# A change to a kernel

A Trainium2 kernel in Tile for eight cores. Each change is traced through the code before it is run; then its result is given, and at the end why.

## The inputs

From the reference program:

~~~python
D_MODEL = 1024
BATCH = 1
SEQ = 256
DEPTH = 2
ROPE_THETA = 10000.0
NORM_EPS = 1e-6
Q_BLOCK = 128
A_HEADS = 8
A_NOPE = 64
A_ROPE = 32
A_KV_RANK = 128
A_V_DIM = 64
A_SCALE = (A_NOPE + A_ROPE) ** -0.5
IDX_HEADS = 8
IDX_DIM = 64
TOPK_MAX = 256
B_HEADS = 4
B_QK_DIM = 64
B_V_DIM = 2 * B_QK_DIM
C_HEADS = 16
C_GROUPS = 4
C_HPG = C_HEADS // C_GROUPS
C_DIM = 64
CMP_LEN = 32
CMP_STRIDE = 16
CMP_HIDDEN = 128
SEL_BLOCK = 64
SEL_TOPN = 16
WINDOW = 512
C_Q_BLOCK = 16
D_FF = -(-8 * D_MODEL // (3 * 256)) * 256
EVEN_SPLITS = [A_HEADS * A_NOPE, A_HEADS * A_ROPE, A_KV_RANK, A_ROPE, IDX_HEADS * IDX_DIM, IDX_DIM, IDX_HEADS,
               B_HEADS * 2 * B_QK_DIM, B_HEADS * 2 * B_QK_DIM, B_HEADS * B_V_DIM]
EVEN_IN = sum(EVEN_SPLITS)
ODD_SPLITS = [C_HEADS * C_DIM] + [C_GROUPS * C_DIM] * 6 + [C_HEADS * 3]
ODD_IN = sum(ODD_SPLITS)
kernel_name = 'hybrid_dsa_diff_nsa_trunk'
_drawn_inputs = setup_float32
def setup_float32(seed: int = 0) -> dict:
    key = jax.random.key(0)
    k = jax.random.split(key, 19)
    n_even = (DEPTH + 1) // 2
    n_odd = DEPTH // 2
    out_gain = (2 * DEPTH) ** -0.5
    return {
        'x': jax.random.normal(k[0], (BATCH, SEQ, D_MODEL), jnp.float32),
        'norm_mix': _gain(k[1], (DEPTH, D_MODEL)),
        'norm_ffn': _gain(k[2], (DEPTH, D_MODEL)),
        'norm_final': _gain(k[3], (D_MODEL,)),
        'ev_w_in': _w(k[4], (n_even, D_MODEL, EVEN_IN), D_MODEL),
        'ev_kv_gain': _gain(k[5], (n_even, A_KV_RANK)),
        'ev_w_uk': _w(k[6], (n_even, A_HEADS, A_NOPE, A_KV_RANK), A_KV_RANK),
        'ev_w_uv': _w(k[7], (n_even, A_HEADS, A_KV_RANK, A_V_DIM), A_KV_RANK),
        'ev_lambda': 0.1 * jax.random.normal(k[8], (n_even, 4, B_QK_DIM), jnp.float32),
        'ev_subln': _gain(k[9], (n_even, B_V_DIM)),
        'ev_w_out': _w(k[10], (n_even, D_MODEL, D_MODEL), D_MODEL, out_gain),
        'od_w_in': _w(k[11], (n_odd, D_MODEL, ODD_IN), D_MODEL),
        'od_cmp_pe': 0.1 * jax.random.normal(k[12], (n_odd, 2, CMP_LEN, C_DIM), jnp.float32),
        'od_cmp_w1': _w(k[13], (n_odd, 2, CMP_LEN * C_DIM, CMP_HIDDEN), CMP_LEN * C_DIM),
        'od_cmp_w2': _w(k[14], (n_odd, 2, CMP_HIDDEN, C_DIM), CMP_HIDDEN),
        'od_w_out': _w(k[15], (n_odd, D_MODEL, D_MODEL), D_MODEL, out_gain),
        'ffn_w_gate': _w(k[16], (DEPTH, D_MODEL, D_FF), D_MODEL),
        'ffn_w_up': _w(k[17], (DEPTH, D_MODEL, D_FF), D_MODEL),
        'ffn_w_down': _w(k[18], (DEPTH, D_FF, D_MODEL), D_FF, out_gain),
    }
def setup_float32(seed=0):
    import zlib
    import numpy as np
    out = dict(_drawn_inputs(seed))
    spreads = {}
    factors = {'norm_mix': 3.728,
     'norm_ffn': 4.942,
     'norm_final': 9.046,
     'ev_kv_gain': 8.0,
     'ev_subln': 8.0,
     'od_cmp_pe': 14.114}
    for name, (base, spread) in spreads.items():
        noise = np.random.default_rng([zlib.crc32(name.encode()), seed]).standard_normal(out[name].shape)
        drawn = base * np.exp(spread * noise) if base else spread * noise
        out[name] = __import__('jax').numpy.asarray(drawn.astype(out[name].dtype))
    for name, factor in factors.items():
        out[name] = (out[name] * factor).astype(out[name].dtype)
    return out
def setup_inputs():
    return {k: jnp.asarray(v).astype(jnp.bfloat16) for k, v in setup_float32(0).items()}
~~~

## The kernel

This version passes the check below. Parts that the changes do not touch are left out, as marked.

~~~python
import math
from contextlib import ExitStack
import ml_dtypes
import numpy as np
from concourse import bass, mybir
from concourse.masks import make_identity
F32 = mybir.dt.float32
BF = mybir.dt.bfloat16
ALU = mybir.AluOpType
ACTF = mybir.ActivationFunctionType
AX = mybir.AxisListType
G8 = [list(range(8))]
HALF = (0, 1)
# ... lines 14 to 30 left out
def _tables():
# ... lines 32 to 40 left out
    valid = ((np.arange(2)[None, :] * 128 + p[:, None]) >= 31).astype(np.float32)
# ... lines 42 to 51 left out
    cmt = np.zeros((128, 256), np.float32)
    cmt[:15] = np.where(ok, 0.0, NEG)
    cmq = np.zeros((128, 2, 16), np.float32)
# ... lines 55 to 69 left out
def _body(tc, ins, outs):
    nc = tc.nc
    out = outs[0]
    V, S, G, PE, SY = nc.vector, nc.scalar, nc.gpsimd, nc.tensor, nc.sync
# ... lines 74 to 78 left out
    with tc.sbuf_pool(name="sb", bufs=1) as pool, \
# ... lines 80 to 83 left out
        def sb(shape, dt, name, tag=None, bufs=1):
            if tag is None:
                return pool.tile(shape, dt, name=name)
            return pool.tile(shape, dt, name=name, tag=tag, bufs=bufs)
# ... lines 88 to 92 left out
        pm, pt, pa = ps_of(pmm, "mm"), ps_of(ptr, "tr"), ps_of(pacc, "acc")
        def mm(o, l, r, start=True, stop=True):
            PE.matmul(o, l, r, start=start, stop=stop, skip_group_check=True)
# ... lines 96 to 102 left out
        def exchange(dsts, srcs, **how):
            cc, sent = group["cc"], []
            for d, f in zip(dsts, srcs):
                src, sem = f(), next(group["sems"])
                sent.append((sem, cc.remote_dma_broadcast_einops(d, src, remote_sem=sem, **how), d))
            for sem, n, d in sent:
                cc.wait_inc(sem, n, acquire=[d])
        AG = dict(repeat="R p f -> S p R f")
        A2A = dict(rearrange="R p S f -> S p R f")
# ... lines 112 to 117 left out
        got = {n: [sb([128, 8, 128], BF, f"{n}a{t}") for t in HALF] for n in ("x1", "rd0", "x2", "o1", "x3", "rd1", "x4")}
        both = lambda *names: [a[:] for n in names for a in got[n]]
        ppid = PE.partition_id()
        hoff = (ppid % 2) * 128
        spid = S.partition_id()
        S.preload_act_table(ACTF.Exp)
        x_own = sb([64, 1024], BF, "x_own")
        x_tok = sb([128, 2, 1024], BF, "x_tok")
        xr = ins["x"][0].rearrange("(t p) f -> p t f", p=128)
        gl = sb([40, 128], BF, "gl")
        wev = ins["ev_w_in"][0].rearrange("(k p) n -> p k n", p=128)
        wX = sb([128, 8, 584], BF, "wX")
        SY.dma_start(out=x_tok[:, 0, :], in_=xr[:, 0, :])
        S.dma_start(out=x_own[0:32, :], in_=ins["x"][0, bass.ds(spid * 32, 32), :])
        SY.dma_start(out=gl[0:16, :], in_=ins["norm_mix"].rearrange("l (k p) -> (l k) p", p=128))
        SY.dma_start(out=x_tok[:, 1, :], in_=xr[:, 1, :])
        for i in range(2):
            SY.dma_start(out=wX[:, 4 * i:4 * i + 4, :], in_=wev[:, 4 * i:4 * i + 4, 928:1512])
        SY.dma_start(out=gl[16:32, :], in_=ins["norm_ffn"].rearrange("l (k p) -> (l k) p", p=128))
        SY.dma_start(out=gl[32:40, :], in_=ins["norm_final"].rearrange("(k p) -> k p", p=128))
        tab = sb([128, 626], F32, "tab")
        SY.dma_start(out=tab[:], in_=d_static[:, :])
        pid = SY.partition_id()
        hb = pid // 2
        SY.dma_start(out=x_own[32:64, :], in_=ins["x"][0, bass.ds(pid * 32, 32), :])
        pcf = sb([128, 320], F32, "pcf")
        SY.dma_start(out=pcf[:], in_=d_pc[bass.ds(pid, 1), :, :].rearrange("a p f -> p (a f)"))
        pcb = sb([128, 384], BF, "pcb")
        SY.dma_start(out=pcb[:], in_=d_pcb[bass.ds(pid, 1), :, :].rearrange("a p f -> p (a f)"))
        wq = sb([128, 8, 96], BF, "wq")
        SY.dma_start(out=wq[:, :, 0:64], in_=wev[:, :, bass.ds(pid * 64, 64)])
        SY.dma_start(out=wq[:, :, 64:96], in_=wev[:, :, bass.ds(pid * 32 + 512, 32)])
        wK = sb([128, 8, 160], BF, "wK")
        SY.dma_start(out=wK[:], in_=wev[:, :, 768:928])
        wukb = sb([64, 128], BF, "wukb")
        SY.dma_start(out=wukb[:], in_=ins["ev_w_uk"][0, bass.ds(pid, 1)].rearrange("h d c -> (h d) c"))
        kvg = sb([32, 128], BF, "kvg")
        SY.dma_start(out=kvg[:], in_=ins["ev_kv_gain"][0:1, :].to_broadcast([32, 128]))
        wB = sb([128, 8, 384], BF, "wB")
        for i, o in enumerate((1512, 2024, 2536)):
            SY.dma_start(out=wB[:, :, i * 128:(i + 1) * 128], in_=wev[:, :, bass.ds(hb * 128 + o, 128)])
        sbt = sb([128, 672], BF, "sbt")
        SY.dma_start(out=sbt[:], in_=d_sbf[:, :])
        slg = sb([128, 128], BF, "slg")
        SY.dma_start(out=slg[:], in_=ins["ev_subln"][0:1, :].to_broadcast([128, 128]))
        lamb = sb([128, 256], BF, "lamb")
        SY.dma_start(out=lamb[:], in_=ins["ev_lambda"].rearrange("a i d -> a (i d)").to_broadcast([128, 256]))
        wuv = sb([128, 8, 64], BF, "wuv")
        SY.dma_start(out=wuv[:], in_=ins["ev_w_uv"][0].rearrange("h c d -> c h d"))
        xoc = sb([128, 2, 128], BF, "xoc")
        SY.dma_start(out=xoc[:], in_=xr[:, :, bass.ds(pid * 128, 128)])
        def load_ffn(l):
            wgu = sb([128, 8, 704], BF, f"wgu{l}", "wgu")
            wg, wu = wgu[:, :, 0:352], wgu[:, :, 352:704]
            SY.dma_start(out=wg, in_=ins["ffn_w_gate"][l].rearrange("(k p) n -> p k n", p=128))
            SY.dma_start(out=wu, in_=ins["ffn_w_up"][l].rearrange("(k p) n -> p k n", p=128))
            wd = sb([128, 3, 1024], BF, f"wd{l}", "wd")
            def load_down():
                SY.dma_start(out=wd[:, 0:2, :], in_=ins["ffn_w_down"][l, 0:256, :].rearrange("(k p) n -> p k n", p=128))
                SY.dma_start(out=wd[0:96, 2, :], in_=ins["ffn_w_down"][l, 256:352, :])
            return wg, wu, wd, load_down
        idb = sb([128, 128], BF, "idb")
        make_identity(nc, idb[:])
        idf = sb([128, 128], F32, "idf")
        make_identity(nc, idf[:])
        mhalf = sb([128, 4], F32, "mhalf")
        G.memset(mhalf[:], -0.5)
        onesb = sb([128, 1], BF, "onesb")
        G.memset(onesb[:], 1.0)
        biasA = sb([64, 256], BF, "biasA")
        G.memset(biasA[:], 0.0)
        zw = sb([128, 512], BF, "zw")
        V.memset(zw[:], 0.0)
        sendQ = sb([128, 8, 32], F32, "sendQ")
# ... lines 192 to 209 stand in the diff
        esel = tab[:, 384:416]
        iwm = tab[:, 416:432].rearrange("p (r h) -> p r h", r=2)
        valid = tab[:, 432:434]
        esel4 = tab[:, 434:562]
        eselg = tab[:, 562:626].rearrange("p (g q) -> p g q", g=2)
        trib, triT, r4b, cmt = sbt[:, 0:128], sbt[:, 128:256], sbt[0:64, 256:384], sbt[:, 384:640]
        cmq = sbt[:, 640:672].rearrange("p (t n) -> p t n", t=2)
# ... lines 217 to 221 left out
        def warm(n):
            pw = pt([128, 512], "pw")
            for _ in range(n):
                mm(pw[:], zw[:, 0:128], zw[:])
        def rsqrt_col(dst, ss, n, eng=V):
            shp = list(dst.shape)
            tmp = pool.tile([128, shp[1]], F32, name=f"rs{cnt[0]}")
            cnt[0] += 1
            eng.tensor_scalar(tmp[0:shp[0]], ss, 1.0 / n, EPS, ALU.mult, ALU.add)
            G.tensor_tensor(dst, tmp[0:shp[0]], mhalf[0:shp[0], 0:shp[1]], ALU.pow)
# ... lines 232 to 236 left out
        warm(3)
        pgT = pa([128, 40], "pgT", BF)
        PE.transpose(pgT[:, 0:16], gl[0:16, :], idb[0:16, 0:16])
# ... lines 240 to 244 left out
        for t in HALF:
            S.activation(junk[:], x_tok[:, t, :], ACTF.Square, accum_out=ssx[:, t:t + 1])
        xhi = sb([128, 8, 256], BF, "xhi")
        xlo = sb([128, 8, 256], BF, "xlo")
        pxs = [pm([128, 2, 256], "px", BF) for _ in range(4)]
        pxo = pa([128, 8, 32], "pxo", BF)
        def px_half(t):
            for k in range(8):
                PE.transpose(pxs[k % 4][:, k // 4, t * 128:(t + 1) * 128], x_tok[:, t, k * 128:(k + 1) * 128], idb[:])
        px_half(0)
        for k in range(8):
            PE.transpose(pxo[:, k, :], x_own[0:32, k * 128:(k + 1) * 128], idb[0:32, 0:32])
# ... lines 257 to 259 left out
        V.tensor_tensor(xof[:], pxo[:], gT[:, 0:8].unsqueeze(2).to_broadcast([128, 8, 32]), ALU.mult)
        G.tensor_copy(xoh[:, :, 0, :], xof[:])
        G.tensor_tensor(xoh[:, :, 1, :], xof[:], xoh[:, :, 0, :], ALU.subtract)
        xohf = xoh[:].rearrange("p k a q -> p k (a q)")
        for k in range(8):
            px = pxs[k % 4][:, k // 4, :]
            S.activation(xhi[:, k, :], px, ACTF.Copy, scale=gT[:, k:k + 1])
            V.scalar_tensor_tensor(xlo[:, k, :], px, gT[:, k:k + 1], xhi[:, k, :], ALU.mult, ALU.subtract)
        rsqrt_col(rx[:, 0:2], ssx[:, 0:2], 1024.0, G)
        warm(5)
        pIQ = pa([128, 336], "pIQ")
        pIK = [pa([128, 64], "pIK"), pt([128, 64], "pIK")]
        pw = pt([128, 512], "pw")
# ... lines 273 to 290 left out
        rope_parts(v4(uq[:]), v4(vq[:]), v4(pIQ[:, 0:256]), co64.unsqueeze(1).to_broadcast([128, 4, 64]),
                   so64.unsqueeze(1).to_broadcast([128, 4, 64]), 32, V)
        yiw = sb([128, 8], F32, "yiw")
        G.memset(yiw[0:64], 0.0)
# ... lines 295 to 350 left out
        S.activation(rel[:, 1, :], prs[1][:], ACTF.Relu)
        V.tensor_scalar(rel[:, 0, :], prs[0][:], 0.0, None, ALU.max)
        pg2 = pt([128, 40], "pg2", BF)
        PE.transpose(pg2[:], gl[:], idb[0:40, 0:40])
        pKo = pm([64, 160], "pKo")
        for k in range(8):
            mm(pKo[:], xohf[:, k, :], wK[:, k, :], start=(k == 0), stop=(k == 7))
        psc = pa([64, 128], "psc")
        for r in (1, 0):
            for h in HALF:
                mm(psc[h * 32:h * 32 + 32, :], ew[:, r, :], rel[:, r, h * 128:(h + 1) * 128], start=(r == 1), stop=(r == 0))
        yK = sb([64, 160], F32, "yK")
        S.activation(yK[:], pKo[:], ACTF.Copy, scale=rx[0:64, 2:3])
        S.copy(gT[:, 16:40], pg2[:, 16:40])
# ... lines 365 to 367 left out
        V.tensor_tensor(sc[:], psc[:], cown2, ALU.add)
# ... lines 369 to 382 left out
        vBr = sb([128, 3, 128], F32, "vBr")
        def brope(i, c, s, eng):
            u, v, y = (v4(a[:, i], 2) for a in (uB, vBr, yB))
            return [lambda: eng.tensor_tensor(u, y, c, ALU.mult),
                    lambda: eng.tensor_tensor(v[:, :, 0:32], y[:, :, 32:64], s[:, :, 0:32], ALU.mult),
                    lambda: eng.tensor_tensor(v[:, :, 32:64], y[:, :, 0:32], s[:, :, 32:64], ALU.mult),
                    lambda: eng.tensor_tensor(vBr[:, i], vBr[:, i], uB[:, i], ALU.add)]
        pBq = pm([128, 128], "pBq")
        def bq(ks):
            for k in ks:
                mm(pBq[:], xhi[:, k, bass.ds(hoff, 128)], wB[:, k, 0:128], start=(k == 0), stop=False)
                mm(pBq[:], xlo[:, k, bass.ds(hoff, 128)], wB[:, k, 0:128], start=False, stop=(k == 7))
        pk32 = pa([32, 160], "pk32")
        mm(pk32[:], esel[0:64, :], yK[:])
        pqn = pt([64, 256], "pqn")
        for t in range(2):
            PE.transpose(pqn[:, t * 128:(t + 1) * 128], yq[:, t, 0:64], idf[:])
        pqr = pt([32, 256], "pqr")
        for t in range(2):
            PE.transpose(pqr[:, t * 128:(t + 1) * 128], vQ[:, t, :], idf[:])
        bq(range(0, 4))
        yk32 = sb([32, 160], F32, "yk32")
        S.copy(yk32[:], pk32[:])
        ssc = sb([32, 1], F32, "ssc")
        S.activation(junk[0:32, 0:128], yk32[:, 0:128], ACTF.Square, accum_out=ssc[:])
        qTn = sb([64, 256], F32, "qTn")
        S.copy(qTn[:], pqn[:])
        S.copy(sendR[:], pqr[:].rearrange("p (s f) -> p s f", s=8))
# ... lines 411 to 413 left out
        rope_parts(v4(kro[:], 1), v4(krt[:], 1), v4(yk32[:, 128:160], 1), co32[0:32].unsqueeze(1), so32[0:32].unsqueeze(1), 16, G)
        rsqrt_col(rc[:], ssc[:], 128.0, G)
        G.tensor_tensor(kro[:], kro[:], krt[:], ALU.add)
        ckg = sb([32, 128], F32, "ckg")
        topk(range(0, 2), [lambda: None, lambda: None, lambda: V.tensor_tensor(ckg[:], yk32[:, 0:128], kvg[:], ALU.mult)])
        pql = pm([128, 256], "pql")
# ... lines 420 to 422 left out
        S.activation(ckv[:], ckg[:], ACTF.Copy, scale=rc[:])
        S.copy(sendQ[:], pql[:].rearrange("p (s f) -> p s f", s=8))
        pkT = pt([128, 64], "pkT")
        PE.transpose(pkT[:, 0:32], ckv[:], idf[0:32, 0:32])
        PE.transpose(pkT[0:32, 32:64], kro[:], idf[0:32, 0:32])
        S.activation(yB[:, 2, :], pBq[:], ACTF.Copy, scale=rxh[:])
        S.copy(sendK[:], pkT[:, 0:32])
        S.copy(sendL[:], pkT[0:32, 32:64])
        lam_init = 0.8 - 0.6 * math.exp(0.0)
        lp = sb([128, 2, 64], F32, "lp")
        lv = lamb[:].rearrange("p (a b d) -> p a b d", a=2, b=2)
        G.tensor_tensor(lp[:], lv[:, :, 0, :], lv[:, :, 1, :], ALU.mult)
        exchange([recvR[:], recvQ[:]], [lambda: sendR[:], lambda: sendQ[:]], **A2A)
        exchange([recvK[:], recvL[:]], [lambda: sendK[:], lambda: sendL[:]], **AG)
        wo0 = sb([128, 8, 128], BF, "wo0")
        G.memset(wo0[0:1, 0, 0:1], 0.0)
# ... lines 439 to 444 stand in the diff
            S.activation(junk[:, 0:64], lp[:, i, :], ACTF.Copy, accum_out=ls[:, i:i + 1])
        S.activation(le[:], ls[:], ACTF.Exp)
        pBk = [pm([128, 128], "pBk") for _ in range(2)]
        for t in HALF:
            for k in range(8):
                mm(pBk[t][:], xhi[:, k, t * 128:(t + 1) * 128], wB[:, k, 128:256], start=(k == 0), stop=False)
                mm(pBk[t][:], xlo[:, k, t * 128:(t + 1) * 128], wB[:, k, 128:256], start=False, stop=(k == 7))
            S.activation(yB[:, t, :], pBk[t][:], ACTF.Copy, scale=rx[:, t:t + 1])
        topk(range(2, 4))
        topk(range(4, 8), brope(2, ch64.unsqueeze(1).to_broadcast([128, 2, 64]), sh64.unsqueeze(1).to_broadcast([128, 2, 64]), V))
        for f in brope(0, cos64[:, 0:1, :].to_broadcast([128, 2, 64]), sin64[:, 0:1, :].to_broadcast([128, 2, 64]), G):
            f()
        nlam = sb([128, 1], F32, "nlam")
        G.tensor_tensor(nlam[:], le[:, 1:2], le[:, 0:1], ALU.subtract)
        G.tensor_scalar(nlam[:], nlam[:], -lam_init, 0.0, ALU.add, ALU.add)
        slgf = sb([128, 128], F32, "slgf")
        G.tensor_scalar(slgf[:], slg[:], 1.0 - lam_init, 0.0, ALU.mult, ALU.add)
        def fold(w, gcol, eng, ks=range(8)):
            for k in ks:
                if eng is V:
                    V.tensor_scalar(w[:, k, :], w[:, k, :], gT[:, gcol + k:gcol + k + 1], None, ALU.mult)
                else:
                    G.tensor_scalar(w[:, k, :], w[:, k, :], gT[:, gcol + k:gcol + k + 1], 1.0, ALU.mult, ALU.mult)
        fold(ffw0[0], 16, G)
        kr = brope(1, cos64[:, 1:2, :].to_broadcast([128, 2, 64]), sin64[:, 1:2, :].to_broadcast([128, 2, 64]), V)
        mhi = m8[32:64].rearrange("p a b -> p (a b)")
        mrev = bass.AP(tensor=mhi.tensor, offset=mhi.offset + 63, ap=[list(mhi.ap[0]), [-1, 64]])
# ... lines 472 to 477 left out
        V.tensor_reduce(mb[:, 0:1], mb[:], axis=AX.X, op=ALU.min)
        kr[2]()
        for h in HALF:
            V.tensor_scalar(thr[h * 32:h * 32 + 32], mb[:, 0:1], -1.0e29, None, ALU.max)
        kr[3]()
        for h in HALF:
# ... lines 484 to 486 left out
        denA, mxA, nmA, rA = (sb([128, 2], F32, n) for n in ("denA", "mxA", "nmA", "rA"))
        pA = [sb([128, 256], BF, f"pA{r}") for r in range(2)]
        qlT = recvQ[:].rearrange("p h q -> p (h q)")
        qrT = recvR[:].rearrange("p h q -> p (h q)")
        def bv(t):
            ps = pm([128, 128], "pBv")
# ... lines 493 to 504 stand in the diff
            mm(ps[:], qlT[:, r * 128:(r + 1) * 128], recvK[:], start=True, stop=False)
# ... lines 506 to 511 stand in the diff
        ckvT = sb([128, 256], F32, "ckvT")
        S.copy(ckvT[:].rearrange("p (r q) -> p r q", r=8), recvK[:])
        kbT = sb([128, 256], F32, "kbT")
        S.copy(kbT[:], pkb[:])
        for r in range(2):
            mm(sA[r][:], r4b, biasA[:], start=False, stop=True)
        sB = [pm([128, 256], "sB") for _ in range(2)]
        for m in range(2):
            mm(sB[m][:], qbT[m * 64:(m + 1) * 64, :], kbT[m * 64:(m + 1) * 64, :], start=True, stop=False)
            mm(sB[m][:], idb[:], cbh, start=False, stop=True)
        pck = pt([128, 2, 128], "pck")
        for t in range(2):
            PE.transpose(pck[:, t, :], ckvT[:, t * 128:(t + 1) * 128], idf[:])
        denB, mxB, nmB, rB = (sb([128, 2], F32, n) for n in ("denB", "mxB", "nmB", "rB"))
        pB = [sb([128, 256], BF, f"pB{m}") for m in range(2)]
        pps = [pt([128, 2, 128], "ppT", BF) for _ in range(2)]
        pTa = sb([128, 2, 2, 128], BF, "pTa")
        ckvb = sb([128, 2, 128], BF, "ckvb")
        for r in range(2):
            V.reduce_max(mxA[:, r:r + 1], sA[r][:], axis=AX.X)
            V.tensor_scalar(nmA[:, r:r + 1], mxA[:, r:r + 1], -SC, None, ALU.mult)
            S.activation(pA[r][:], sA[r][:], ACTF.Exp, scale=SC, bias=nmA[:, r:r + 1], accum_out=denA[:, r:r + 1])
        for m in range(2):
            V.reduce_max(mxB[:, m:m + 1], sB[m][:], axis=AX.X)
            V.tensor_scalar(nmB[:, m:m + 1], mxB[:, m:m + 1], -0.125, None, ALU.mult)
            S.activation(pB[m][:], sB[m][:], ACTF.Exp, scale=0.125, bias=nmB[:, m:m + 1], accum_out=denB[:, m:m + 1])
            V.reciprocal(rA[:, m:m + 1], denA[:, m:m + 1])
            V.tensor_scalar(pA[m][:], pA[m][:], rA[:, m:m + 1], None, ALU.mult)
            for kt in range(2):
# ... lines 541 to 546 stand in the diff
        pTb = sb([128, 2, 2, 128], BF, "pTb")
        for m in range(2):
            for kt in range(2):
                PE.transpose(pbt[m][:, kt, :], pB[m][:, kt * 128:(kt + 1) * 128], idb[:])
        pol = pm([128, 256], "pol")
        for r in range(2):
            for kt in range(2):
                mm(pol[:, r * 128:(r + 1) * 128], ckvb[:, kt, :], pTa[:, r, kt, :], start=(kt == 0), stop=(kt == 1))
        S.copy(pTb[:, 0], pbt[0][:])
        V.tensor_copy(pTb[:, 1], pbt[1][:])
        pob = pm([128, 2, 128], "pob")
        for m in (1, 0):
            for kt in range(2):
                mm(pob[:, m], pTb[:, m, kt, :], vB[:, kt, :], start=(kt == 0), stop=(kt == 1))
        olT = sb([128, 256], BF, "olT")
        S.copy(olT[:], pol[:])
# ... lines 563 to 568 left out
        V.scalar_tensor_tensor(ob[:], pob[:, 0], rB[:, 0:1], ob1[:], ALU.mult, ALU.add)
        poa = pm([128, 4, 32], "poa")
        for h in range(8):
            mm(poa[(h % 2) * 64:(h % 2) * 64 + 64, h // 2, :], wuv[:, h, :], olT[:, h * 32:(h + 1) * 32])
        oaT = sb([128, 4, 32], BF, "oaT")
        S.copy(oaT[:], poa[:])
        warm(4)
# ... lines 576 to 581 stand in the diff
            V.tensor_tensor(obg[:], ob[:], slgf[:], ALU.mult)
            obn = sb([128, 128], BF, "obn")
            V.tensor_scalar(obn[:], obg[:], rb[:], None, ALU.mult)
            pobT = pt([128, 128], "pobT", BF)
            PE.transpose(pobT[:], obn[:], idb[:])
            obT = sb([128, 128], BF, "obT")
            V.tensor_copy(obT[:], pobT[:])
            return obT[:]
        exchange([oaAll[:], obAll[:]], [lambda: oaT[:].rearrange("p a f -> p (a f)"), ob_part], **AG)
        pxr = pt([128, 256], "pxr", BF)
        for t in range(2):
            PE.transpose(pxr[:, t * 128:(t + 1) * 128], xoc[:, t, :], idb[:])
        xo = sb([128, 256], F32, "xo")
        S.copy(xo[:], pxr[:])
        oav = oaAll[:].rearrange("p r (a f) -> p r a f", a=4)
        fold(ffw0[1], 16, V)
        def share(name, part):
            xa = got[name]
            xf = [sb([128, 128], F32, f"{name}{t}") for t in HALF]
            def src(t):
                def f():
                    ps, res = part(t)
                    xb = sb([128, 128], BF, f"{name}b{t}")
                    V.tensor_tensor(xb[:], ps, res, ALU.add)
                    V.tensor_tensor(xf[t][:], ps, res, ALU.add)
                    return xb[:]
                return f
            exchange([a[:] for a in xa], [src(t) for t in HALF], **AG)
            return xf, xa
        def squares(name, xa, t):
            sq = sb([128, 8, 128], BF, f"{name}sq{t}", "sq", 2)
            V.tensor_tensor(sq[:, 0:5], xa[t][:, 0:5], xa[t][:, 0:5], ALU.mult)
            S.activation(sq[:, 5:8], xa[t][:, 5:8], ACTF.Square)
            return sq
        def row_rstd(name, sq, t):
            ps = pt([128, 1], f"{name}ss")
            for k in range(8):
                mm(ps[:], sq[:, k, :], onesb[:], start=(k == 0), stop=(k == 7))
            r = sb([128, 1], F32, f"{name}r{t}")
            rsqrt_col(r[:], ps[:], 1024.0)
            return r
        def ffn(l, xa, w, xres, fill, loads):
            wg, wu, wd = w[0:3]
            loads()
            sq = [squares(f"f{l}", xa, t) for t in HALF]
            pg, pu, r = [], [], []
            def up(t, ww, name):
                ps = pm([128, 352], name)
                for k in range(8):
                    mm(ps[:], xa[t][:, k, :], ww[:, k, :], start=(k == 0), stop=(k == 7))
                return ps
            acts = [sb([128, 352], BF, f"a{l}{t}", "aa", 2) for t in HALF]
            actT = [sb([128, 3, 128], BF, f"actT{l}{t}", f"actT{t}") for t in HALF]
            def act(t):
                sg = sb([128, 352], F32, f"sg{l}{t}", "sg", 2)
                S.activation(sg[:], pg[t][:], ACTF.Silu, scale=r[t][:])
                V.scalar_tensor_tensor(acts[t][:], pu[t][:], r[t][:], sg[:], ALU.mult, ALU.mult)
            def tr(t):
                pT = pt([128, 3, 128], "pactT", BF)
                for i, (o, n) in enumerate(FCH):
                    PE.transpose(pT[0:n, i, :], acts[t][:, o:o + n], idb[:])
# ... lines 643 to 650 stand in the diff
                            mm(ps[:, n, :], wd[0:sz, i, (n4 * 4 + n) * 128:(n4 * 4 + n + 1) * 128], actT[t][0:sz, i, :],
                               start=(i == 0), stop=(i == 2))
                    (S.copy if n4 else V.tensor_copy)(pd[t][:, n4 * 4:n4 * 4 + 4, :], ps[:])
                return pd[t][:]
            pg.append(up(0, wg, "pg"))
            r.append(row_rstd(f"f{l}", sq[0], 0))
            pu.append(up(0, wu, "pu"))
            act(0)
            pg.append(up(1, wg, "pg"))
            r.append(row_rstd(f"f{l}", sq[1], 1))
            tr(0)
# ... lines 662 to 679 stand in the diff
            ps = pm([128, 128], "pmix")
            for k in range(4):
                mm(ps[:], wo0[:, k, :], oav[:, 4 * t:4 * t + 4, k, :], start=(k == 0), stop=False)
            for j in range(4):
                mm(ps[:], wo0[:, 4 + j, :], obAll[:, 2 * j + t, :], start=False, stop=(j == 3))
            return ps[:], xo[:, t * 128:(t + 1) * 128]
        warm(2)
        S.preload_act_table(ACTF.Silu)
# ... lines 688 to 708 stand in the diff
            ppe = pt([128, 32], "ppe", BF)
            PE.transpose(ppe[:], pel[:], idb[0:32, 0:32])
            S.copy(peT[:], ppe[:])
            pbi = pt([128, 2], "pbi")
            for i in range(2):
                for l in range(16):
                    mm(pbi[:, i:i + 1], cw1[:, i, l, :], peT[:, i * 16 + l:i * 16 + l + 1], start=(l == 0), stop=(l == 15))
# ... lines 716 to 723 stand in the diff
        SY.dma_start(out=wo1[:], in_=ins["od_w_out"][0].rearrange("(k p) n -> p k n", p=128))
# ... lines 725 to 733 stand in the diff
        t1 = sb([128, 2, 320], BF, "t1")
        rtb = sb([128, 2, 128], BF, "rtb")
        G.tensor_copy(rtb[:], ropet[:, :, 0:128])
        gt = sb([128, 2, 6], F32, "gt")
        rh = sb([128, 2], F32, "rh")
        cT = sb([128, 2, 128], BF, "cT")
        sqm = [squares("m1", x2a, t) for t in HALF]
        p1 = [pm([128, 512], "p1") for _ in HALF]
        pgt, r1 = [], []
        def in_proj(t, ks):
            for k in ks:
                mm(p1[t][:], x2a[t][:, k, :], w1[:, k, 0:512], start=(k == 0), stop=(k == 7))
        def gates(t):
            pg = pt([128, 6], "pgate")
            for k in range(8):
                mm(pg[:], x2a[t][:, k, :], w1[:, k, 512:518], start=(k == 0), stop=(k == 7))
            pgt.append(pg)
        def rotate(t):
            S.activation(y1[:, t, :], p1[t][:, 0:320], ACTF.Copy, scale=r1[t][:])
            y5, yr5, t5 = (a[:, t].rearrange("p (w d) -> p w d", w=5) for a in (y1, yr1, t1))
            rope_parts(t5, yr5, y5, rtb[:, t:t + 1, 0:64].to_broadcast([128, 5, 64]),
                       rtb[:, t:t + 1, 64:128].to_broadcast([128, 5, 64]), 32, V)
            V.tensor_tensor(yr1[:, t], yr1[:, t], t1[:, t], ALU.add)
            S.activation(yvc[:, t, :], p1[t][:, 448:512], ACTF.Copy, scale=r1[t][:])
            V.tensor_scalar(rh[:, t:t + 1], r1[t][:], 0.5, None, ALU.mult)
        def values(t):
            S.activation(va[:, t, :, 0:64], v4(p1[t][:, 320:448], 2), ACTF.Copy, scale=r1[t][:])
            S.activation(gt[:, t, :], pgt[t][:], ACTF.Tanh, scale=rh[:, t:t + 1])
        pTq, pTc = [], []
        def transposes(t):
            pT = pa([64, 4, 128], "pqkT", BF)
            for i in range(4):
                PE.transpose(pT[:, i, :], yr1[:, t, i * 64:(i + 1) * 64], idb[:])
            pC = pt([64, 2, 128], "pcT", BF)
            PE.transpose(pC[:, 0, :], yr1[:, t, 256:320], idb[:])
            PE.transpose(pC[:, 1, :], yvc[:, t, :], idb[:])
            pTq.append(pT)
            pTc.append(pC)
        def spread(t, eng):
# ... lines 773 to 780 stand in the diff
            S.copy(cT[64:128, :, t * 64:(t + 1) * 64], pcv[:, :, :, 1])
        in_proj(0, range(0, 2))
        r1.append(row_rstd("m1", sqm[0], 0))
        in_proj(0, range(2, 8))
        gates(0)
        rotate(0)
        in_proj(1, range(0, 3))
        r1.append(row_rstd("m1", sqm[1], 1))
        in_proj(1, range(3, 6))
        values(0)
        transposes(0)
        in_proj(1, range(6, 8))
# ... lines 793 to 820 stand in the diff
                mm(phd[:, i, :], cw1[:, i, l, :], cT[:, i, l:l + 113:8], start=(l == 0), stop=(l == 15))
# ... lines 822 to 911 stand in the diff
        o1a = got["o1"]
        S.preload_act_table(ACTF.Silu)
        exchange([a[:] for a in o1a], [lambda: o_part(0), lambda: o_part(1)], **AG)
        fold(ffw1[0], 24, V)
        fold(ffw1[1], 24, V, range(0, 4))
        fold(ffw1[1], 24, G, range(4, 8))
        warm(4)
        dg = sb([128, 8, 128], BF, "dg")
        for k in range(8):
            G.tensor_scalar(dg[:, k, :], idb[:], gT[:, 32 + k:33 + k], 1.0, ALU.mult, ALU.mult)
        def part3(t):
            ps = pm([128, 128], "pm1")
            for k in range(8):
                mm(ps[:], wo1[:, k, :], o1a[t][:, k, :], start=(k == 0), stop=(k == 7))
            return ps[:], x2[t][:]
        x3, x3a = share("x3", part3)
        open_group(both("rd1", "x4"))
        warm(4)
        part4 = ffn(1, x3a, ffw1, lambda t: x3[t][:], lambda: warm(3), lambda: None)
        x4, x4a = share("x4", part4)
        group["stack"].close()
        warm(5)
        outr = out[0].rearrange("(t p) f -> p t f", p=128)
        sqf = [squares("fin", x4a, t) for t in HALF]
        rf = [row_rstd("fin", sqf[t], t) for t in HALF]
        for t in HALF:
            pf = [pm([128, 512], "pf") for _ in range(2)]
# ... lines 939 to 942 left out
            S.activation(of[:, 0:512], pf[0][:], ACTF.Copy, scale=r[:])
            V.tensor_scalar(of[:, 512:1024], pf[1][:], r[:], None, ALU.mult)
            SY.dma_start(out=outr[:, t, 0:512], in_=of[:, 0:512])
            SY.dma_start(out=outr[:, t, 512:1024], in_=of[:, 512:1024])
~~~

## The check

Each version is built for the chip and then run in the instruction-level simulator with its race detector on. The run must end, and the outputs must be finite and agree with the reference within bounds. A version can fail by a data race, a semaphore race, a deadlock, NaN or inf, wrong values, a read of memory that it has not written, or a refusal by the build. The simulator fills memory that was never written with NaN and refuses most reads of bytes that still belong to an earlier tile. Tile gives a tile its slot at its first write; tiles of one tag take their slots in the order in which the code first writes them, while other ready work may be reordered; a deadlock over slots is found when the kernel is built.

## Change 1, to the kernel above

~~~diff
--- before.py
+++ after.py
@@ -192,18 +192,19 @@
         sendR = sb([32, 8, 32], BF, "sendR")
         qa = sb([128, 2, 256], BF, "qa")
         V.memset(qa[64:128], 0.0)
-        ka = sb([128, 4, 256], BF, "ka")
-        kca = sb([128, 2, 15], BF, "kca")
-        for u in range(4):
-            G.tensor_copy(ka[64:128, u, :], idb[64:128, 64 + u:65 + u].to_broadcast([64, 256]))
+        ka = sb([128, 2, 256], BF, "ka")
+        kca = sb([128, 15], BF, "kca")
+        gev = sb([128, 2, 32], BF, "gev")
+        pcq = sb([128, 2, 2, 32], BF, "pcq")
+        vcg = sb([64, 2, 65], BF, "vcg")
+        for a in (ka[64:128], kca[64:128], gev[:], pcq[:], vcg[:]):
+            G.memset(a, 0.0)
         for h in range(2):
-            G.tensor_copy(kca[64:128, h, :], idb[64:128, 96 + h:97 + h].to_broadcast([64, 15]))
+            G.memset(vcg[h * 32:h * 32 + 32, h, 64:65], 1.0)
         sendK = sb([128, 32], F32, "sendK")
         sendL = sb([32, 32], BF, "sendL")
         va = sb([128, 2, 2, 65], BF, "va")
         V.memset(va[:, :, :, 64:65], 1.0)
-        vcg = sb([15, 65], BF, "vcg")
-        V.memset(vcg[:, 64:65], 1.0)
         ropet = tab[:, 0:384].rearrange("p (t c) -> p t c", t=2)
         cos64, sin64 = ropet[:, :, 0:64], ropet[:, :, 64:128]
         cos32, sin32 = ropet[:, :, 128:160], ropet[:, :, 160:192]
@@ -439,6 +440,24 @@
         SY.dma_start(out=wo0[:], in_=ins["ev_w_out"][0].rearrange("(k p) n -> p k n", p=128))
         ffw0 = load_ffn(0)
         ffw0[3]()
+        wod = ins["od_w_in"][0].rearrange("(k p) n -> p k n", p=128)
+        w1 = sb([128, 8, 518], BF, "w1")
+        cw1 = sb([128, 2, 16, 128], BF, "cw1")
+        cw2 = sb([128, 2, 64], BF, "cw2")
+        pel = sb([32, 128], BF, "pel")
+        wo1 = sb([128, 8, 128], BF, "wo1")
+        SY.dma_start(out=w1[:, :, 0:128], in_=wod[:, :, bass.ds(pid * 128, 128)])
+        W1B = ((128, 1536), (192, 2048), (256, 1024), (320, 1792), (384, 2304), (448, 1280))
+        def load_w1(pieces):
+            for dst, o in pieces:
+                G.memset(w1[0:1, 0, dst:dst + 1], 0.0)
+                SY.dma_start(out=w1[:, :, dst:dst + 64], in_=wod[:, :, bass.ds(hb * 64 + o, 64)])
+        def load1():
+            load_w1(W1B[1:])
+            SY.dma_start(out=w1[:, :, 512:518], in_=wod[:, :, bass.ds(pid * 6 + 2560, 6)])
+            SY.dma_start(out=cw1[:, 0], in_=ins["od_cmp_w1"][0, 0].rearrange("(l p) e -> p l e", p=128))
+            SY.dma_start(out=pel[:], in_=ins["od_cmp_pe"][0].rearrange("i (l m) d -> (i l) (m d)", m=2))
+            SY.dma_start(out=cw2[:], in_=ins["od_cmp_w2"][0].rearrange("i e d -> e i d"))
         ls = sb([128, 2], F32, "ls")
         le = sb([128, 2], F32, "le")
         for i in range(2):
@@ -493,12 +512,6 @@
             for k in range(8):
                 mm(ps[:], xhi[:, k, t * 128:(t + 1) * 128], wB[:, k, 256:384], start=(k == 0), stop=(k == 7))
             S.activation(vB[:, t, :], ps[:], ACTF.Copy, scale=rx[:, t:t + 1])
-        bv(0)
-        bv(1)
-        pqb = pt([128, 128], "pqb")
-        PE.transpose(pqb[:], vBr[:, 2, :], idf[:])
-        qbT = sb([128, 128], F32, "qbT")
-        S.copy(qbT[:], pqb[:])
         sA = []
         for r in range(2):
             ps = pa([128, 256], "sA")
@@ -506,6 +519,11 @@
             sA.append(ps)
         for r in range(2):
             mm(sA[r][:], qrT[:, r * 128:(r + 1) * 128], recvL[:], start=False, stop=False)
+        pqb = pt([128, 128], "pqb")
+        PE.transpose(pqb[:], vBr[:, 2, :], idf[:])
+        bv(0)
+        qbT = sb([128, 128], F32, "qbT")
+        S.copy(qbT[:], pqb[:])
         pkb = pt([128, 256], "pkb")
         for t in range(2):
             PE.transpose(pkb[:, t * 128:(t + 1) * 128], vBr[:, t, :], idf[:])
@@ -541,6 +559,7 @@
                 PE.transpose(pps[m][:, kt, :], pA[m][:, kt * 128:(kt + 1) * 128], idb[:])
             if m == 0:
                 S.copy(ckvb[:], pck[:])
+                bv(1)
         S.copy(pTa[:, 0], pps[0][:])
         V.tensor_copy(pTa[:, 1], pps[1][:])
         pbt = [pa([128, 2, 128], "pbT", BF) for _ in range(2)]
@@ -576,6 +595,7 @@
         ssb = sb([128, 1], F32, "ssb")
         S.activation(junk[:, 0:128], ob[:], ACTF.Square, accum_out=ssb[:])
         def ob_part():
+            load_w1(W1B[:1])
             rb = sb([128, 1], F32, "rb")
             rsqrt_col(rb[:], ssb[:], 128.0)
             obg = sb([128, 128], F32, "obg")
@@ -643,8 +663,8 @@
                 V.tensor_copy(actT[t][:, 0:2, :], pT[:, 0:2, :])
                 S.copy(actT[t][0:96, 2, :], pT[0:96, 2, :])
             pd = [sb([128, 8, 128], BF, f"pd{l}{t}", f"pd{t}") for t in HALF]
-            def down(t):
-                for n4 in range(2):
+            def down(t, ns=(0, 1)):
+                for n4 in ns:
                     ps = pm([128, 4, 128], "pdn")
                     for n in range(4):
                         for i, (o, sz) in enumerate(FCH):
@@ -662,18 +682,19 @@
             pu.append(up(1, wu, "pu"))
             act(1)
             rd = got[f"rd{l}"]
+            def first():
+                down(0, (0,))
+                tr(1)
+                return down(0, (1,))
             def second():
-                tr(1)
                 o = down(1)
                 fill()
                 return o
-            exchange([a[:] for a in rd], [lambda: down(0), second], **A2A)
+            exchange([a[:] for a in rd], [first, second], **A2A)
             def part(t):
                 ps = pm([128, 128], "prd")
                 for c in range(8):
                     mm(ps[:], idb[:], rd[t][:, c, :], start=(c == 0), stop=(c == 7))
-                if t == 0:
-                    warm(3)
                 return ps[:], xres(t)
             return part
         def part1(t):
@@ -688,21 +709,6 @@
         x1, x1a = share("x1", part1)
         open_group(both("rd0", "x2", "o1", "x3"))
         warm(4)
-        wod = ins["od_w_in"][0].rearrange("(k p) n -> p k n", p=128)
-        w1 = sb([128, 8, 518], BF, "w1")
-        cw1 = sb([128, 2, 16, 128], BF, "cw1")
-        cw2 = sb([128, 2, 64], BF, "cw2")
-        pel = sb([32, 128], BF, "pel")
-        wo1 = sb([128, 8, 128], BF, "wo1")
-        def load1():
-            G.memset(w1[0:1, 0, 0:1], 0.0)
-            SY.dma_start(out=w1[:, :, 0:128], in_=wod[:, :, bass.ds(pid * 128, 128)])
-            for dst, o in ((128, 1536), (192, 2048), (256, 1024), (320, 1792), (384, 2304), (448, 1280)):
-                SY.dma_start(out=w1[:, :, dst:dst + 64], in_=wod[:, :, bass.ds(hb * 64 + o, 64)])
-            SY.dma_start(out=w1[:, :, 512:518], in_=wod[:, :, bass.ds(pid * 6 + 2560, 6)])
-            SY.dma_start(out=cw1[:, 0], in_=ins["od_cmp_w1"][0, 0].rearrange("(l p) e -> p l e", p=128))
-            SY.dma_start(out=pel[:], in_=ins["od_cmp_pe"][0].rearrange("i (l m) d -> (i l) (m d)", m=2))
-            SY.dma_start(out=cw2[:], in_=ins["od_cmp_w2"][0].rearrange("i e d -> e i d"))
         peT = sb([128, 32], BF, "peT")
         hbias = sb([128, 2], F32, "hbias")
         def fill0():
@@ -716,8 +722,9 @@
             S.copy(hbias[:], pbi[:])
         def fill1():
             warm(3)
-            fold(w1, 8, V, range(0, 4))
+            fold(w1, 8, V, range(0, 5))
         part2 = ffn(0, x1a, ffw0, lambda t: x1[t][:], fill1, load1)
+        fold(w1, 8, G, range(5, 8))
         x2, x2a = share("x2", part2)
         G.memset(cw1[0:1, 1, 0, 0:1], 0.0)
         SY.dma_start(out=cw1[:, 1], in_=ins["od_cmp_w1"][0, 1].rearrange("(l p) e -> p l e", p=128))
@@ -725,9 +732,7 @@
         ffw1 = load_ffn(1)
         ffw1[3]()
         S.preload_act_table(ACTF.Exp)
-        fold(w1, 8, V, range(4, 6))
-        fold(w1, 8, G, range(6, 8))
-        warm(5)
+        warm(2)
         y1 = sb([128, 2, 320], BF, "y1")
         yvc = sb([128, 2, 64], BF, "yvc")
         yr1 = sb([128, 2, 320], BF, "yr1")
@@ -773,8 +778,7 @@
             tk = slice(t * 128, (t + 1) * 128)
             cp = S.copy if eng is S else eng.tensor_copy
             cp(qa[0:64, :, tk], pTq[t][:, 0:2, :])
-            cp(ka[0:64, 0:2, tk], pTq[t][:, 2:4, :])
-            G.tensor_copy(ka[0:64, 2:4, tk], ka[0:64, 0:2, tk])
+            cp(ka[0:64, :, tk], pTq[t][:, 2:4, :])
         def spread_c(t):
             pcv = pTc[t][:].rearrange("p i (n m) -> p i n m", m=2)
             S.copy(cT[0:64, :, t * 64:(t + 1) * 64], pcv[:, :, :, 0])
@@ -793,28 +797,23 @@
         rotate(1)
         spread(0, S)
         gates(1)
+        fill0()
+        spread_c(0)
+        values(1)
+        G.tensor_scalar(gt[:], gt[:], 0.5, 0.5, ALU.mult, ALU.add)
+        gv = gt[:].rearrange("p t (h b) -> p t h b", h=2)
+        G.tensor_tensor(gv[:, :, :, 0], gv[:, :, :, 0], valid.unsqueeze(2).to_broadcast([128, 2, 2]), ALU.mult)
         pS0 = pm([128, 4, 128], "s0")
-        pS1 = [pm([128, 2, 256], "s1") for _ in range(2)]
         mx1 = sb([128, 2, 4], F32, "mx1")
-        nm1 = sb([128, 2, 4], BF, "nm1")
+        nm1 = sb([128, 2, 4], F32, "nm1")
         for u in range(4):
             mm(pS0[:, u, :], qa[:, u // 2, 0:128], ka[:, u % 2, 0:128], start=True, stop=False)
             mm(pS0[:, u, :], idb[:], trib, start=False, stop=True)
-        spread_c(0)
         transposes(1)
+        V.reduce_max(mx1[:, 0, :], pS0[:], axis=AX.X)
+        spread_c(1)
         spread(1, V)
-        V.reduce_max(mx1[:, 0, :], pS0[:], axis=AX.X)
-        V.tensor_scalar(nm1[:, 0, :], mx1[:, 0, :], -1.0, None, ALU.mult)
-        spread_c(1)
-        values(1)
-        for u in range(4):
-            o = pS1[u // 2][:, u % 2, :]
-            mm(o, qa[:, u // 2, 128:256], ka[:, u % 2, :], start=True, stop=False)
-            mm(o[:, 128:256], idb[:], trib, start=False, stop=True)
-        for h in range(2):
-            V.reduce_max(mx1[:, 1, 2 * h:2 * h + 2], pS1[h][:], axis=AX.X)
-        V.tensor_scalar(nm1[:, 1, :], mx1[:, 1, :], -1.0, None, ALU.mult)
-        fill0()
+        V.tensor_scalar(nm1[:, 0, :], mx1[:, 0, :], -0.125, None, ALU.mult)
         phd = pm([128, 2, 15], "phd")
         for i in range(2):
             for l in range(16):
@@ -822,90 +821,98 @@
         hd = sb([128, 2, 15], F32, "hd")
         h2 = sb([128, 2, 15], F32, "h2")
         th = sb([128, 2, 15], F32, "th")
-        ge = sb([128, 2, 15], BF, "ge")
-        for i in range(2):
-            S.activation(hd[:, i, :], phd[:, i, :], ACTF.Identity, bias=hbias[:, i:i + 1])
-        G.tensor_tensor(h2[:], hd[:], hd[:], ALU.mult)
-        G.tensor_scalar(h2[:], h2[:], 0.044715, 1.0, ALU.mult, ALU.add)
-        G.tensor_tensor(h2[:], h2[:], hd[:], ALU.mult)
+        ge = sb([128, 15], BF, "ge")
+        V.tensor_tensor(hd[:], phd[:], hbias[:].unsqueeze(2).to_broadcast([128, 2, 15]), ALU.add)
+        V.tensor_tensor(h2[:], hd[:], hd[:], ALU.mult)
+        V.tensor_scalar(h2[:], h2[:], 0.044715, 1.0, ALU.mult, ALU.add)
+        V.tensor_tensor(h2[:], h2[:], hd[:], ALU.mult)
+        p0 = sb([128, 4, 128], BF, "p0")
+        p1e = sb([128, 4, 256], BF, "p1e")
+        for u in range(2):
+            S.activation(p0[:, u, :], pS0[:, u, :], ACTF.Exp, scale=0.125, bias=nm1[:, 0, u:u + 1])
         S.activation(th[:], h2[:], ACTF.Tanh, scale=math.sqrt(2.0 / math.pi))
-        pnm = pt([128, 256], "pnm", BF)
-        for t in HALF:
-            PE.transpose(pnm[64:68, t * 128:(t + 1) * 128], nm1[:, t, :], idb[:])
-        V.tensor_copy(qa[64:68], pnm[64:68].unsqueeze(1).to_broadcast([4, 2, 256]))
-        V.scalar_tensor_tensor(ge[:], th[:], 1.0, hd[:], ALU.add, ALU.mult)
-        pTs = []
-        def scores(u):
-            h = u // 2
-            ps = pm([128, 384], "sT")
-            mm(ps[:, 0:256], ka[:, u, 0:128], qa[:, h, :], start=True, stop=False)
-            mm(ps[:, 0:128], idb[:], triT, start=False, stop=True)
-            mm(ps[:, 256:384], ka[:, u, 128:256], qa[:, h, 128:256], start=True, stop=False)
-            mm(ps[:, 256:384], idb[:], triT, start=False, stop=True)
-            p = sb([128, 384], BF, f"p1{u}")
-            S.activation(p[:], ps[:], ACTF.Exp, scale=0.125)
-            pTs.append(p)
-        scores(0)
+        for u in range(2, 4):
+            S.activation(p0[:, u, :], pS0[:, u, :], ACTF.Exp, scale=0.125, bias=nm1[:, 0, u:u + 1])
+        pS1 = []
+        for h in range(2):
+            ps = pm([128, 2, 256], "s1")
+            for b in range(2):
+                mm(ps[:, b, :], qa[:, h, 128:256], ka[:, b, :], start=True, stop=False)
+                mm(ps[:, b, 128:256], idb[:], trib, start=False, stop=True)
+            pS1.append(ps)
+        V.scalar_tensor_tensor(ge[:], th[:, 0], 1.0, hd[:, 0], ALU.add, ALU.mult)
+        bc = lambda a: a.unsqueeze(1).to_broadcast([128, 2, 15])
+        V.scalar_tensor_tensor(gev[:, :, 0:15], bc(th[:, 1]), 1.0, bc(hd[:, 1]), ALU.add, ALU.mult)
         pkc = pt([64, 15], "pkc")
-        mm(pkc[:], cw2[:, 0, :], ge[:, 0, :])
-        pvc = pa([15, 64], "pvc")
-        mm(pvc[:], ge[:, 1, :], cw2[:, 1, :])
-        V.tensor_scalar(kca[0:64], pkc[:].unsqueeze(1).to_broadcast([64, 2, 15]), 0.5, None, ALU.mult)
-        V.tensor_scalar(vcg[:, 0:64], pvc[:], 0.5, None, ALU.mult)
-        scores(1)
-        psq = pm([128, 2, 2, 16], "psq")
-        for t in HALF:
-            for h in range(2):
-                mm(psq[:, t, h, 0:15], qa[:, h, t * 128:(t + 1) * 128], kca[:, h, :], start=True, stop=False)
-                mm(psq[:, t, h, 0:15], idb[:], cmq[:, t, 0:15], start=False, stop=True)
+        mm(pkc[:], cw2[:, 0, :], ge[:])
+        pvc = pa([64, 64], "pvc")
+        mm(pvc[:], gev[:].rearrange("p a b -> p (a b)"), cw2[:, 1, :])
+        for h in range(2):
+            V.reduce_max(mx1[:, 1, 2 * h:2 * h + 2], pS1[h][:], axis=AX.X)
+            V.tensor_scalar(nm1[:, 1, 2 * h:2 * h + 2], mx1[:, 1, 2 * h:2 * h + 2], -0.125, None, ALU.mult)
+            for b in range(2):
+                u = 2 * h + b
+                S.activation(p1e[:, u, :], pS1[h][:, b, :], ACTF.Exp, scale=0.125, bias=nm1[:, 1, u:u + 1])
+            if h == 0:
+                V.tensor_scalar(kca[0:64], pkc[:], 0.5, None, ALU.mult)
+                psq = pm([128, 2, 2, 16], "psq")
+                for t in HALF:
+                    for g in range(2):
+                        mm(psq[:, t, g, 0:15], qa[:, g, t * 128:(t + 1) * 128], kca[:], start=True, stop=False)
+                        mm(psq[:, t, g, 0:15], idb[:], cmq[:, t, 0:15], start=False, stop=True)
+        for h in range(2):
+            V.tensor_scalar(vcg[h * 32:h * 32 + 32, h, 0:64], pvc[h * 32:h * 32 + 32, :], 0.5, None, ALU.mult)
         mxc = sb([128, 2, 2], F32, "mxc")
-        nmc = sb([128, 2, 2], BF, "nmc")
+        pcs = sb([128, 2, 2, 15], F32, "pcs")
         V.reduce_max(mxc[:], psq[:, :, :, 0:15], axis=AX.X)
-        V.tensor_scalar(nmc[:], mxc[:], -1.0, None, ALU.mult)
-        pnc = pt([2, 256], "pnc", BF)
-        for t in HALF:
-            PE.transpose(pnc[:, t * 128:(t + 1) * 128], nmc[:, t, :], idb[:])
-        nmcT = sb([2, 256], BF, "nmcT")
-        V.tensor_copy(nmcT[:], pnc[:])
-        scores(2)
-        scores(3)
-        V.tensor_scalar(gt[:], gt[:], 0.5, 0.5, ALU.mult, ALU.add)
-        gv = gt[:].rearrange("p t (h b) -> p t h b", h=2)
-        V.tensor_tensor(gv[:, :, :, 0], gv[:, :, :, 0], valid.unsqueeze(2).to_broadcast([128, 2, 2]), ALU.mult)
-        psT = pt([15, 2, 256], "psT")
-        for h in range(2):
-            mm(psT[:, h, :], kca[:, h, :], qa[:, h, :], start=True, stop=False)
-            mm(psT[:, h, :], idb[:, 0:15], cmt, start=False, stop=False)
-            mm(psT[:, h, :], idb[0:2, h:h + 1].to_broadcast([2, 15]), nmcT[:], start=False, stop=True)
-        pce = sb([15, 2, 256], BF, "pce")
-        S.activation(pce[:], psT[:], ACTF.Exp, scale=0.125)
+        V.tensor_tensor(pcs[:], psq[:, :, :, 0:15], mxc[:].unsqueeze(3).to_broadcast([128, 2, 2, 15]), ALU.subtract)
+        S.activation(pcq[:, :, :, 0:15], pcs[:], ACTF.Exp, scale=0.125)
+        pT0 = sb([128, 4, 128], BF, "pT0")
+        pT1 = sb([128, 4, 2, 128], BF, "pT1")
+        ppt = pt([128, 4, 128], "pp0", BF)
+        for u in range(4):
+            PE.transpose(ppt[:, u, :], p0[:, u, :], idb[:])
+        V.tensor_copy(pT0[:], ppt[:])
         po = [pa([128, 4, 65], "po") for _ in HALF]
         for u in range(4):
-            b = u % 2
-            mm(po[0][:, u, :], pTs[u][:, 0:128], va[:, 0, b, :])
-            mm(po[1][:, u, :], pTs[u][:, 128:256], va[:, 0, b, :], start=True, stop=False)
-            mm(po[1][:, u, :], pTs[u][:, 256:384], va[:, 1, b, :], start=False, stop=True)
+            mm(po[0][:, u, :], pT0[:, u, :], va[:, 0, u % 2, :])
+        for h in range(2):
+            ppt = pt([128, 2, 2, 128], "pp1", BF)
+            for b in range(2):
+                for kt in range(2):
+                    PE.transpose(ppt[:, b, kt, :], p1e[:, 2 * h + b, kt * 128:(kt + 1) * 128], idb[:])
+            (S.copy if h else V.tensor_copy)(pT1[:, 2 * h:2 * h + 2], ppt[:])
+            if h == 0:
+                pcT = pm([64, 2, 128], "pceT", BF)
+                for t in HALF:
+                    PE.transpose(pcT[:, t, :], pcq[:, t].rearrange("p h n -> p (h n)"), idb[:])
+                pce = sb([64, 2, 128], BF, "pce")
+                V.tensor_copy(pce[:], pcT[:])
         poc = pm([128, 2, 2, 65], "poc")
         for t in HALF:
-            for h in range(2):
-                mm(poc[:, t, h, :], pce[:, h, t * 128:(t + 1) * 128], vcg[:])
+            mm(poc[:, t].rearrange("p h d -> p (h d)"), pce[:, t, :], vcg[:].rearrange("p h d -> p (h d)"))
+        for u in range(4):
+            for kt in range(2):
+                mm(po[1][:, u, :], pT1[:, u, kt, :], va[:, kt, u % 2, :], start=(kt == 0), stop=(kt == 1))
         tm = sb([128, 2, 3, 2, 64], BF, "tm")
         cf = sb([128, 2, 2, 3], F32, "cf")
         cfv = cf[:].rearrange("p t h b -> p t b h")
-        for t in HALF:
+        def weigh(t):
             c = cfv[:, t, 1:3, :]
             pv = po[t][:].rearrange("p (h b) d -> p b h d", h=2)
             V.reciprocal(c, pv[:, :, :, 64])
             V.tensor_tensor(c, c, gv[:, t].rearrange("p h b -> p b h")[:, 1:3, :], ALU.mult)
             V.tensor_tensor(tm[:, t, 1:3], pv[:, :, :, 0:64], c.unsqueeze(3).to_broadcast([128, 2, 2, 64]), ALU.mult)
+        weigh(0)
         c = cf[:, :, :, 0]
         V.reciprocal(c, poc[:, :, :, 64])
         V.tensor_tensor(c, c, gv[:, :, :, 0], ALU.mult)
         V.tensor_tensor(tm[:, :, 0], poc[:, :, :, 0:64], c.unsqueeze(3).to_broadcast([128, 2, 2, 64]), ALU.mult)
+        weigh(1)
         def o_part(t):
             pso = pm([128, 128], "pso")
-            for b in (1, 2, 0):
-                mm(pso[:], tm[:, t, b].rearrange("p h d -> p (h d)"), idb[:], start=(b == 1), stop=(b == 0))
+            for b in ((0, 1, 2) if t else (1, 2, 0)):
+                mm(pso[:], tm[:, t, b].rearrange("p h d -> p (h d)"), idb[:], start=(b == 1 - t), stop=(b == 2 * t))
             o1 = sb([128, 128], BF, f"o1{t}")
             (V.tensor_copy if t else S.copy)(o1[:], pso[:])
             return o1[:]
~~~

### Trace

1. Hunks in order.
 - Setup: `ka` becomes [128,2,256], `kca` [128,15], `vcg` [64,2,65]; `gev` and `pcq` are new; `gev`, `pcq`, `vcg` are zeroed on GpSimd; two ones columns go into `vcg`.
 - Weights: `w1`, `cw1`, `cw2`, `pel`, `wo1` move up; `load_w1` is split off.
 - Layer 0: `pqb` and `bv` move; `bv(1)` goes into the m == 0 trip; `ob_part` starts one load.
 - ffn: `down` takes `ns`, `first` and `second` are rearranged, a `warm(3)` goes.
 - Fold of `w1` becomes 0..4 on V and 5..7 on G.
 - Layer 1: `fill0` moves up; scores are exponentiated with queries on partitions and then transposed; the compressed branch becomes block diagonal; `weigh` and the `o_part` order change.

2. Zero fills. `qa[64:128]` is set to 0.0 and no longer overwritten; `ka[64:128]` and `kca[64:128]` are 0.0. Rows 0:64 come from `spread` and from `V.tensor_scalar(kca[0:64], pkc[:], 0.5, ...)`. So the K=128 products contain the 64 true rows plus zeros. `gev` and `pcq` are fully zeroed before columns 0:15 are filled, so nothing unwritten enters a matmul.

3. Does the load split leave a hole in `w1`? Columns 0:128 load directly; W1B covers 128, 192, 256, 320, 384, 448, each 64 wide, up to 512; then 512:518. `ob_part` loads the first piece, `load1` the other five. Each gating memset touches one element that its own DMA overwrites, an overlap Tile orders. `fold(w1, 8, V, range(0, 5))` and G's 5..8 cover all eight k once, after the loads in code and before `in_proj`. `cw1[:, 1]` is loaded before the moved `fill0`. Nothing is missing.

4. Layer 0 order. The mm tag has at least four slots, since `pxs` holds four tiles together; tr and acc need two. New mm order: pBv0, sB0, sB1, pBv1, pol, pob. pBv0 ends in its S activation, so pol has a release behind it. tr order: pqb, pkb, pck, pps0, pps1. pps1 needs pck's slot, freed by `S.copy(ckvb[:], pck[:])`, which depends only on pck. `vB[:, 1]` is written in trip m=0, before `pob` reads it. This closes.

5. ffn. `first` runs n4=0 for t=0, then `tr(1)`, then n4=1 and returns the whole `pd[0]`. Both halves 0:4 and 4:8 are written before the send. `tr(1)` reads `acts[1]` written by `act(1)`. `second` still finds `actT[1]` filled.

6. Could the moved `fill0` deadlock on tr? The first writes run ss0, pgate0, ss1, pcT0, pgate1, ppe, pbi, pcT1, pkc. With two slots, pcT0 and pgate1 may both be live when `ppe` wants one, and their readers `spread_c(0)` and `values(1)` stand later in the code. Test the dependences: `spread_c(0)` reads only pcT0 and writes `cT`; `values(1)` reads p1, pgate1, `r1` and `rh`, none from `fill0`. Neither needs a tr tile allocated later, so they are ready work that may pass the blocked `S.copy(peT[:], ppe[:])`. Either frees a slot, ppe goes on, then pbi, then pcT1. No cycle exists. A scheduler that refused to move ScalarE work past that copy would stick, so some risk remains.

7. Other tags in layer 1. acc: pqkT0, pqkT1, pvc, po0, po1. po1 needs a slot freed by the two `vcg` writes, which stand earlier. mm: p1 twice, s0, phd, s1 twice, psq, pcT, poc, pso twice. s1 takes p1 slots, released by `rotate` and `values`; psq waits on the s0 exponentials, phd or s1, none of which needs psq. No cycle.

8. Local attention values. `nm1 = -0.125*max`, and the activation computes exp(0.125 s − 0.125 max), F32 bias per partition. Trip u=0: qa head 0, ka 0; u=3: qa head 1, ka 1; `trib` masks the diagonal tile exactly as the old maxima did. For t=1, `ps[:, b, :]` spans 256 keys and the mask lands on 128:256. Transposed, `pT1[:, u, kt, :]` has keys on partitions and meets `va[:, kt, u % 2, :]`. The ones column gives a matching denominator. Each u's group in `po[1]` finishes before the next start; the Trainium skill's PSUM page says `first_mm` clears bits and not data, so finished columns stay.

9. Compressed branch. `gev` flattens to 64 columns, so `pvc` is [64,64] with values in rows 0..14 and 32..46, zeros in 15..31 and 47..63. `vcg` copies start at partition 0 and 32 on both sides, legal quadrant starts. `pcq[:, t]` flattened h-major gives `pce` row 32h+n, matching `vcg` row 32h+n, column block h. Off-diagonal blocks are zero, so heads do not mix. The ones column is 1.0 even at rows 15..31, but `pcq` is 0 there, so the denominator sums 15 terms. Could it be 0? The maximum is subtracted per row, so one term is exp(0)=1; fully masked rows are finite and zeroed by `valid`.

10. gelu and shapes. hd = phd + hbias broadcast over 15, one PSUM input. `bc` repeats th[:, 1] and hd[:, 1] for both blocks. The 0.5 is applied at `kca` and `vcg`. `pcs` reads one PSUM and one SBUF input, within the PSUM page's one-PSUM-input limit for VectorE. The GpSimd operands `gt`, `gv`, `valid` and `w1` are SBUF. Transpose outputs are BF with BF inputs, contiguous even runs.

11. Gates and output. `gt[:, 1]` is written by `values(1)` before the G scaling, which precedes `weigh`. `o_part`: t=0 order 1,2,0 starts at b=1 and stops at b=0; t=1 order 0,1,2 starts at 0 and stops at 2. Right both times.

12. Space: p0, p1e, pT0, pT1 add 6144 bytes per partition against 3072 for the old p1 tiles; ka, pce and nmcT give back 2048. Net growth is near 2 KiB and the total cannot be formed from the printed lines.

13. Forecast: every moved read has its writer first, the block-diagonal algebra agrees, and slots cycle without a loop. The riskiest place is `fill0` asking for tr slots before `spread_c(0)`; it closes because `S.copy(cT[0:64, ...], pcv[:, :, :, 0])` needs nothing from `fill0`. A pass is expected, with a slot deadlock as the leading alternative.

Verdict before the run: it passes the check (chance of passing: 80 in 100).

### Result

The version deadlocked.

~~~text
concourse.bass_interp.DeadlockException: Deadlock detected!
Tile ppe86_1174 (needed by I-1175, InstMatmult from kernel.py::716) is waiting for a slot of tag 'tr' of pool 'ptr' (bufs=2); all of that tag's slots are held by pcT84_1151, pgate85_1165.
If the tiles on a line above must be live at the same time, raise bufs= for their tag or give some of them another tag.
Core 0, ins I-1176, InstTensorCopy from kernel.py::717 deadlocked waiting for instruction I-1175, InstMatmult from kernel.py::716 to complete in instruction I-1176
Core 0, ins I-1178, InstMatmult from kernel.py::95 deadlocked waiting for instruction I-1176, InstTensorCopy from kernel.py::717 to complete in instruction I-1178
Core 0, ins I-1178, InstMatmult from kernel.py::95 deadlocked waiting for instruction I-1175, InstMatmult from kernel.py::716 to start in instruction I-1178
Core 0, ins I-1179, InstMatmult from kernel.py::95 deadlocked waiting for instruction I-1176, InstTensorCopy from kernel.py::717 to complete in instruction I-1179
Core 0, ins I-1179, InstMatmult from kernel.py::95 deadlocked waiting for instruction I-1178, InstMatmult from kernel.py::95 to start in instruction I-1179
Core 0, ins I-1179, InstMatmult from kernel.py::95 deadlocked waiting for instruction I-1175, InstMatmult from kernel.py::716 to start in instruction I-1179
Core 0, ins I-1180, InstMatmult from kernel.py::95 deadlocked waiting for instruction I-1179, InstMatmult from kernel.py::95 to start in instruction I-1180
Core 0, ins I-1181, InstMatmult from kernel.py::95 deadlocked waiting for instruction I-1176, InstTensorCopy from 
~~~

## Trying a fix

Step 6 names this wait and its risk: `ppe86_1174`, first written by I-1175 at line 716, needs a `tr` slot while `pcT84_1151` and `pgate85_1165` hold both. Their readers follow the moved `fill0()`, and did not pass it. A repair must put `spread_c(0)` and `values(1)` before it.

~~~diff
--- before.py
+++ after.py
@@ -798,7 +798,7 @@
         spread(0, S)
         gates(1)
-        fill0()
         spread_c(0)
         values(1)
+        fill0()
         G.tensor_scalar(gt[:], gt[:], 0.5, 0.5, ALU.mult, ALU.add)
         gv = gt[:].rearrange("p t (h b) -> p t h b", h=2)
~~~

With both readers first, `ppe` and `pbi` take the slots of pcT0 and pgate1; the copies to `peT` and `hbias` then free slots for pcT1 and pkc. The later pp0 and two pp1 tiles likewise follow their releases, as do the mm and acc tiles on recount. No tile or space is added. The remaining risk is a fault in the rewritten layer 1 attention or the earlier weight loads that the deadlock hid. Chance of passing: 85 in 100.

The patched version passed the check.

The run confirms that the patched version passes the check; it was not run on a chip. The patch cures the fault: the reads that release both slots are written before `fill0()` claims one. The try said that a repair must put both calls first, which is more than this wait needs. By the printed order one free slot serves `ppe`, and `pbi` can take it again after the copy to `peT`, so one of the two calls before `fill0()` would answer it; that form was not run. The patch gives up the early place of `fill0()`, whose copies on ScalarE now follow those of `spread_c(0)` and `values(1)`. It keeps the rest of the change, and the printed code shows no other place to mend.

## Why change 1 failed

The rule that decides the case, borne out by the failing and passing runs: where each engine issues its instructions in the order written, as under `tc.manual_schedule()`, and `bufs=` is not raised nor another tag given, a claim on a full tag must come after the reads that free a slot of it, when those reads would otherwise stand behind an instruction of the same engine that waits for the claim. Before change 1, `fill0()` stood after `spread_c(1)` and `values(1)`, and that place protected it.

On a chip. The build stops while the instructions are being ordered, so no program exists and nothing reaches a chip.

The trace in hindsight. Step 6 went wrong, and step 13 repeated it. Step 6 had the exact tiles and order of claims, then closed on "so they are ready work that may pass the blocked `S.copy(peT[:], ppe[:])`". That "may" was taken as "will". The absence of a data dependence was checked; the need for the freeing reads to overtake an earlier instruction of their own engine was left as "some risk remains". The printed code shows that need: each read of `pcT` and `pgate` is on `S`, and the blocked copy stands before them on `S`. The earlier place of `fill0()`, after those reads, was not compared.

The passing run shows no second fault behind the deadlock. Step 12 is incomplete in a way that decides nothing: the items it lists leave 6144 less 3072 less 2048, or 1024 bytes per partition. It leaves out `gev`, `pcq` and `pcs`, which add 624 bytes, and smaller changes such as the wider `vcg`. With them the growth is about 1.7 KiB, so its rough total stands though its list does not add up to it.

To carry over. When a change moves a block that claims slots of a full tag, check that for each claim the reads that free one slot are written before it, above all where they share an engine with an instruction that waits on the claim. Where each engine issues its instructions in the order written, a schedule that would have to overtake that instruction is not a closing line.
